# A change to a kernel

A Trainium2 kernel in raw Bass. Each change is traced through the code before it is run; then its result is given, and at the end why.

## The inputs

From the reference program:

~~~python
D_MODEL = 1024
BATCH = 1
SEQ = 512
DEPTH = 1
N_META = 16
BLOCK = 128
PAD = BLOCK - N_META
CHUNK = 64
HG_HEADS = D_MODEL // 128
HG_DK = 128
HG_DV = 128
HG_KDIM = HG_HEADS * HG_DK
HG_WIDTH = HG_HEADS * HG_DV
DA_HEADS = D_MODEL // 128
DA_D = 64
DA_WIDTH = DA_HEADS * 2 * DA_D
ROPE_DIM = DA_D // 4
ROPE_THETA = 500000.0
EPS = 1e-6
PROJ_SIZES = (HG_KDIM, HG_KDIM, HG_WIDTH, HG_WIDTH,
              DA_WIDTH, DA_WIDTH, DA_WIDTH, DA_WIDTH, D_MODEL, D_MODEL)
PROJ_WIDTH = sum(PROJ_SIZES)
kernel_name = "hgrn2_diffattn_gated_hybrid"
_drawn_inputs = setup_inputs
def setup_inputs(seed: int = 0) -> dict:
    key = jax.random.key(seed)
    ks = jax.random.split(key, 14)
    f32 = jnp.float32
    nrm = lambda k, shape, s: jax.random.normal(k, shape, f32) * s
    return {
        "x": nrm(ks[0], (BATCH, SEQ, D_MODEL), 1.0),
        "meta_tokens": nrm(ks[1], (N_META, D_MODEL), 1.0),
        "norm_g": 1.0 + nrm(ks[2], (DEPTH, D_MODEL), 0.02),
        "w_in": nrm(ks[3], (DEPTH, D_MODEL, PROJ_WIDTH), D_MODEL ** -0.5),
        "hg_lb_logits": nrm(ks[4], (DEPTH + 1, HG_KDIM), 0.5),
        "hg_norm_g": 1.0 + nrm(ks[5], (DEPTH, HG_DV), 0.02),
        "da_lambda": nrm(ks[6], (DEPTH, 4, DA_D), 0.1),
        "da_norm_g": 1.0 + nrm(ks[7], (DEPTH, 2 * DA_D), 0.02),
        "w_branch_a": nrm(ks[8], (DEPTH, HG_WIDTH, D_MODEL), HG_WIDTH ** -0.5),
        "w_branch_b": nrm(ks[9], (DEPTH, DA_WIDTH, D_MODEL), DA_WIDTH ** -0.5),
        "w_out": nrm(ks[10], (DEPTH, D_MODEL, D_MODEL), D_MODEL ** -0.5),
        "final_g": 1.0 + nrm(ks[11], (D_MODEL,), 0.02),
    }
def setup_inputs(seed=0):
    import zlib
    import numpy as np
    out = dict(_drawn_inputs(seed))
    spreads = {}
    factors = {'norm_g': 3.44, 'hg_norm_g': 8.0, 'da_norm_g': 8.0, 'final_g': 2.827}
    for name, (base, spread) in spreads.items():
        noise = np.random.default_rng([zlib.crc32(name.encode()), seed]).standard_normal(out[name].shape)
        drawn = base * np.exp(spread * noise) if base else spread * noise
        out[name] = __import__('jax').numpy.asarray(drawn.astype(out[name].dtype))
    for name, factor in factors.items():
        out[name] = (out[name] * factor).astype(out[name].dtype)
    return out
~~~

## The kernel

This version passes the check below. Parts that the changes do not touch are left out, as marked.

~~~python
from dataclasses import dataclass
import numpy as np
import concourse.bass as bass
from concourse import mybir
F32 = mybir.dt.float32
F32R = mybir.dt.float32r
BF16 = mybir.dt.bfloat16
U8 = mybir.dt.uint8
ALU = mybir.AluOpType
ACT = mybir.ActivationFunctionType
AX = mybir.AxisListType
P = 128
D = 1024
# ... lines 14 to 17 left out
HEADS = D // P
# ... lines 19 to 36 left out
SLOT_OF = (0, 2, 3, 1)
SETS = 2
UNITS = 4
PARTS = 7
PAIRS = ((HI, HZ), (AV, AZ), (HF, HQ), (AK, AQ))
PAIRS_A_HEAD = len(PAIRS)
PART_ORDER = (0, 1, 4, 5, 3, 6, 2)
T_ORDER = (1, 5, 2, 4)
BY_VECTOR = (0, 1, 5, 6)
BY_DMA = (3, 2, 4)
FIRST = 2 * UNITS
UNITS_END = FIRST + 2 * UNITS
GATES = KT - 2
HEAD_PAIRS = PAIRS_A_HEAD * HEADS - 2
ALL_PAIRS = HEAD_PAIRS + GATES
B0 = UNITS_END + PARTS * ALL_PAIRS + PART_ORDER.index(4) + 1
OPENED = 2 * UNITS
LOWS_OPENED = UNITS + 1
ORDER = [(d, 0) for d in range(4)] + [(d, 1) for d in range(4)] + [(d, j) for d in range(4, KT) for j in range(2)]
BRANCH_UNITS = len(ORDER)
ALL_UNITS = BRANCH_UNITS + 8
Y_BANKS = ((1, 0, 2, 3), (4, 5, 6, 7))
OUT_BANKS = ((1, 4, 0, 5), (2, 6, 3, 7))
SLOTS_FIRST = 8 * UNITS + 4 * PARTS - 2
SLOTS_A_HEAD = 2 * PARTS * PAIRS_A_HEAD
HG_STEPS = ["l1", "l2", "l4", "l8", "l16", "l32", "l64", "keys", "values", "sums", "out", "turn"]
AT_STEPS = ["s0", "s1", "values", "t0", "s2", "a0", "t1", "a1", "t2", "s3", "a2", "t3", "a3", "turn"]
HG, AT = len(HG_STEPS), len(AT_STEPS)
FIRST_HG_AT = dict(zip(HG_STEPS, (2, 6, 10, 14, 17, 20, 23, 27, 29, 31, 35, 51)))
FIRST_AT_AT = dict(zip(AT_STEPS, (16, 16, 28, 31, 32, 34, 34, 36, 37, 40, 43, 48, 50, 57)))
HG_AT = dict(zip(HG_STEPS, (2, 7, 11, 14, 18, 22, 25, 28, 30, 33, 35, 52)))
AT_AT = dict(zip(AT_STEPS, (26, 26, 28, 33, 33, 35, 35, 37, 37, 39, 42, 46, 48, 55)))
@dataclass(frozen=True)
class Pair:
    q: object
# ... lines 72 to 81 stand in the diff
    bias = np.zeros((P, SEQ), np.float32)
    bias[:, SEQ - P:] = np.where(k <= q, np.float32(0), np.float32(NEG))
    masks = np.zeros((P, len(LEVELS), 2, 2, P // 2), np.uint8)
    s = np.arange(P)[:, None]
    j = np.arange(P // 2)[None, :]
    for i, m in enumerate(LEVELS):
        for back in range(2):
            t = (j // m) * 2 * m + m * (1 - back) + j % m
            masks[:, i, back, :, :] = ((s // (2 * m) == t // (2 * m)) & ((s // m) % 2 == back))[:, None, :]
    half = ROPE_DIM // 2
    inv = np.float32(ROPE_THETA) ** (-np.arange(half, dtype=np.float32) * np.float32(2.0) / np.float32(ROPE_DIM))
    ang = np.arange(TOK, dtype=np.float32)[None, :] * inv.astype(np.float32)[:, None]
    cos, sin = np.cos(ang), np.sin(ang)
    rope = np.zeros((P, 2, TOK), np.float32)
    rope[:, 0, :] = 1.0
    for c in (0, DA_D):
        rope[c:c + half, 0], rope[c + half:c + ROPE_DIM, 0] = cos, cos
        rope[c:c + half, 1], rope[c + half:c + ROPE_DIM, 1] = -sin, sin
    return {"c_ident": ident, "c_bias": bias, "c_masks": masks, "c_rope": rope}
def build(nc, x, meta_tokens, norm_g, w_in, lb_logits, hg_norm_g, da_lambda, da_norm_g,
          w_branch_a, w_branch_b, w_out, final_g, c_ident, c_bias, c_masks, c_rope, out):
    x = x.rearrange("b s d -> (b s) d")
    out = out.rearrange("b s d -> (b s) d")
    def at(name, shape, dt, offset):
        size = int(np.prod(shape[1:])) * {BF16: 2, U8: 1}.get(dt, 4)
        return nc.alloc_sbuf_tensor_at(name, shape, dt, offset=offset), offset + (size + 31) // 32 * 32
    base = SCRATCH + 128
    uT_hi, o = at("uT_hi", [P, KT, TOK], F32R, base)
    uT_lo, o = at("uT_lo", [P, KT, TOK], F32R, o)
    t_hi, o = at("t_hi", [P, 4, KT // 2, SEQ // 2], F32R, o)
    t_raw, _ = at("t_raw", [P, 4, KT // 2, SEQ // 2], F32, o)
    t_lo, o = at("t_lo", [P, 4, KT // 2, SEQ // 2], F32R, o)
    w_raw, o = at("w_raw", [P, 2 * SETS, UNIT], F32, o)
    w_sum, o = at("w_sum", [P, SETS, BLK], F32, o)
    w_hi, o = at("w_hi", [P, UNIT_SLOTS, UNIT], F32R, o)
# ... lines 117 to 168 left out
    rows_in, o2 = at("rows_in", [2 * HEADS + 2, P], F32, o2)
# ... lines 170 to 184 left out
    lbt = cols(2 * HEADS + 2)
    f_mul, f_neg, f_add, e_0, e_1, e_m = (cols(HEADS) for _ in range(6))
# ... lines 187 to 208 left out
    pair_lo = {j: sem(f"pair_lo{j}") for j in range(PARTS)}
    part_neg = {j: sem(f"part_neg{j}") for j in BY_DMA}
# ... lines 211 to 217 left out
    part_added = {j: sem(f"part_added{j}") for j in BY_DMA}
# ... lines 219 to 222 left out
    t2_sum, t4_sum = sem("t2_sum"), sem("t4_sum")
    oahi_ready, oalo_ready = sem("oahi_ready"), sem("oalo_ready")
    v_pre, a_pre, g_pre, pe_pre = sem("v_pre"), sem("a_pre"), sem("g_pre"), sem("pe_pre")
    x_half = sem("x_half")
    u_ready_hi, u_ready_lo = sem("u_ready_hi"), sem("u_ready_lo")
    x_squared, x_ms, x_rstd, x_normed, x_turned = (sem(n) for n in (
        "x_squared", "x_ms", "x_rstd", "x_normed", "x_turned"))
    sec_taken = sem("sec_taken")
    dve_own = sem("dve_own")
    k_ready, lvl_ready, lvl_taken = sem("k_ready"), sem("lvl_ready"), sem("lvl_taken")
    hg_done, at_done = sem("hg_done"), sem("at_done")
    ktok_ready, va_ready, st_ready = sem("ktok_ready"), sem("va_ready"), sem("st_ready")
    vb_ready = sem("vb_ready")
    rotated, rothi_ready = sem("rotated"), sem("rothi_ready")
    o_squared, ms_ready, rstd_ready, on_ready, og_ready = (sem(n) for n in (
        "o_squared", "ms_ready", "rstd_ready", "on_ready", "og_ready"))
    rope_ready, gate_ready, th_ready = sem("rope_ready"), sem("gate_ready"), sem("th_ready")
    meta_scored, scores_seen = sem("meta_scored"), sem("scores_seen")
    nb_ready, exp_done, p_ready, pT_ready = sem("nb_ready"), sem("exp_done"), sem("p_ready"), sem("pT_ready")
    y_taken, m_sum, mhi_ready, mlo_ready = (sem(n) for n in ("y_taken", "m_sum", "mhi_ready", "mlo_ready"))
    o_done, o_taken, o_sq, o_half, o_gained, o_ms, o_rstd, y_left, y_right = (sem(n) for n in (
        "o_done", "o_taken", "o_sq", "o_half", "o_gained", "o_ms", "o_rstd", "y_left", "y_right"))
    def used(pr, j):
        return UNITS_END + PARTS * pr.q + PART_ORDER.index(j) + 1 + (PARTS if j == 4 else 0)
    def blk(a, i):
        return a[:, i // 2, i % 2 * BLK:(i % 2 + 1) * BLK]
    def part_at(a, j):
        return blk(a, PART_ORDER.index(j))
    def raw_at(r):
        return w_raw[:, r, :]
    def part_src(pr, j):
        a_1, a_2 = raw_at(2 * pr.set), raw_at(2 * pr.set + 1)
        return (a_1[:, 0:BLK], w_sum[:, pr.set, :], a_2[:, 0:BLK], a_1[:, BLK:], a_2[:, BLK:], a_1[:, 0:BLK],
                a_1[:, BLK:])[j]
    def sets_done(pr):
# ... lines 258 to 266 stand in the diff
        if free is not None:
            act.wait_ge(w_used, free)
        act.activation(w_hi[:, slot, :], raw_at(r), ACT.Copy).then_inc(hi_ready, 1)
        if negate:
            act.activation(w_lo[:, slot, :], raw_at(r), ACT.Copy, scale=-1.0).then_inc(unit_neg, 1)
    def unit_lo(eng, n, r, slot, ready):
        eng.wait_ge(hi_ready, n)
        eng.tensor_tensor(w_lo[:, slot, :], raw_at(r), w_hi[:, slot, :].bitcast(F32), ALU.subtract).then_inc(ready, 1)
    def part_hi(act, pr, *js):
        for j in js:
            if j == 5:
                act.wait_ge(sum2_made, pr.q + 1)
            elif j == 6:
                act.wait_ge(sum4_made, pr.q + 1)
            elif j == 1:
                act.wait_ge(s1_added[pr.set], sets_done(pr))
            elif j == 2:
                act.wait_ge(s3_added[pr.set], sets_done(pr))
            elif j == 4:
                act.wait_ge(late_loaded[pr.set], sets_done(pr))
            else:
# ... lines 288 to 294 stand in the diff
            dve.wait_ge(pair_hi[j], pr.q + 1)
            dve.tensor_tensor(part_at(w_lo, j), part_src(pr, j), part_at(w_hi, j).bitcast(F32), ALU.subtract) \
                .then_inc(pair_lo[j], 1)
    def sum_2(dve, pr):
        dve.wait_ge(s1_added[pr.set], sets_done(pr))
        dve.wait_ge(s3_added[pr.set], sets_done(pr))
        dve.wait_ge(*low_done(pr, 0))
        a_11 = raw_at(2 * pr.set)[:, 0:BLK]
        dve.tensor_tensor(a_11, w_sum[:, pr.set, :], a_11, ALU.add).then_inc(sum2_made, 1)
    def sum_4(dve, pr):
        dve.wait_ge(*low_done(pr, 3))
        dve.wait_ge(sum2_made, pr.q + 1)
        a_1 = raw_at(2 * pr.set)
        dve.tensor_tensor(a_1[:, BLK:], a_1[:, 0:BLK], a_1[:, BLK:], ALU.add).then_inc(sum4_made, 1)
    def walk(t, at_e, *dims):
        return bass.AP(t.tensor, t.offset + at_e, [list(t.ap[0])] + [list(d) for d in dims])
    HALF = SEQ // 2
    def backwards(a, k):
        return walk(a[:, k, :], META + HALF + P - 1, (P, CH // 2), (-1, P))
    def first_half(t, m):
        return walk(t, 0, (HALF + m, 2), (2 * m, HALF // (2 * m)), (1, m))
    def second_half(t, m):
        return walk(t, m, (HALF - m, 2), (2 * m, HALF // (2 * m)), (1, m))
    def hg(h, step):
        return HG * (h + 1) + HG_STEPS.index(step) + 1
    def atn(h, step):
        return AT * (h + 1) + AT_STEPS.index(step) + 1
    def s_from(b):
        return n_keys(0) if b == 1 else 0
    def n_keys(b):
        return META + (b + 1) * P
    def gates_at(d):
        if d == 0:
            return kk[:, META:TOK], walk(q_1[:, 0, :], 0, (1, SEQ))
        if d == 1:
# ... lines 330 to 332 left out
    with block:
        @block.sync
        def _(sp):
# ... lines 336 to 339 left out
            def load_pair(pr, before, h, cols):
                sp.wait_ge(pair_lo[6], before.q + 1)
# ... lines 342 to 362 left out
            def loads_of_head(h, last):
                for p in range(PAIRS_A_HEAD):
# ... lines 365 to 376 left out
            sp.dma_start(rows_in[0:2 * HEADS, :], lb_logits.rearrange("r (h p) -> (r h) p", p=P)) \
                .then_inc(rows_ready, 16)
            sp.dma_start(rows_in[2 * HEADS:2 * HEADS + 1, :], hg_norm_g).then_inc(rows_ready, 16)
            sp.dma_start(rows_in[2 * HEADS + 1:2 * HEADS + 2, :], da_norm_g).then_inc(rows_ready, 16)
# ... lines 381 to 404 left out
            with sp.Fori(0, HEADS - 2) as i:
                loads_of_head(i + 1, False)
            loads_of_head(HEADS - 1, True)
            for n in range(GATES):
                before = gate_pair(n - 2) if n >= 2 else pair_of(HEADS - 1, n + 2)
                load_pair(gate_pair(n), before, n + 2, (GA, GB))
            sp.dma_start(g_fin[:, :], final_g.rearrange("(a n) -> a n", a=1).to_broadcast([P, D])) \
                .then_inc(xres_loaded, 16)
            for u, (d, j) in enumerate(ORDER):
                if u < 4:
                    before = gate_pair(GATES - 2 + u // 2)
                    sp.wait_ge(pair_lo[6], before.q + 1)
# ... lines 417 to 426 left out
                    load(u % 4, w_out[4 * half + c:4 * half + c + 1, :, :])
                if half == 0:
                    for i in range(CH):
                        sp.dma_start(x_res[:, i, :], x[i * P:(i + 1) * P, :]).then_inc(xres_loaded, 16)
            for i in range(CH):
                sp.wait_ge(y_right, i + 1)
                sp.dma_start(out[i * P:(i + 1) * P, 512:], y_out[:, i, 512:]).then_inc(right_stored, 16)
            sp.wait_ge(left_stored, 16 * CH)
            sp.wait_ge(right_stored, 16 * CH)
        @block.gpsimd
        def _(pool):
            pool.memset(half_neg, -0.5).then_inc(g_pre, 1)
            for tail in (pT[:, CH, :], v_b[:, CH, :], v_a[:, CH, :], k_tok[:, CH - 1, :]):
                pool.memset(tail, 0.0).then_inc(g_pre, 1)
            pool.wait_ge(g_pre, 1)
            for n, i in enumerate(X_ORDER):
                m = P if i < CH else META
                pool.wait_ge(x_ms, n + 1)
                pool.tensor_tensor(rstd[0:m, i:i + 1], ms[0:m, i:i + 1], half_neg[0:m, 0:1], ALU.pow) \
                    .then_inc(x_rstd, 1)
            def add_unit(n, r, slot):
                pool.wait_ge(unit_neg, n + 1)
                pool.sem_inc(adds_begun, 1)
                pool.dma_start(w_lo[:, slot, :], raw_at(r), accum_op=ALU.add).then_inc(unit_added[n], 16)
            def add_s3(pr):
                r = 2 * pr.set
                pool.wait_ge(w_loaded[r], 16 * pr.loads)
                pool.wait_ge(w_loaded[r + 1], 16 * pr.loads)
                pool.sem_inc(adds_begun, 1)
                pool.dma_start(raw_at(r + 1)[:, 0:BLK], raw_at(r)[:, 0:BLK], accum_op=ALU.add) \
                    .then_inc(s3_added[pr.set], 16)
            def add_s1(pr):
                pool.wait_ge(base_loaded[pr.set], sets_done(pr))
                pool.wait_ge(late_loaded[pr.set], sets_done(pr))
                pool.sem_inc(adds_begun, 1)
                pool.dma_start(w_sum[:, pr.set, :], raw_at(2 * pr.set + 1)[:, BLK:], accum_op=ALU.add) \
                    .then_inc(s1_added[pr.set], 16)
            def add_part(pr, j):
                pool.wait_ge(part_neg[j], pr.q + 1)
                pool.sem_inc(adds_begun, 1)
                pool.dma_start(part_at(w_lo, j), part_src(pr, j), accum_op=ALU.add).then_inc(part_added[j], 16)
            def rstd_pow(n):
                pool.wait_ge(ms_ready, n)
                pool.tensor_tensor(rstd[:, 0:CH], ms[:, 0:CH], half_neg[:, 0:CH], ALU.pow).then_inc(rstd_ready, 1)
            def head(h):
                p_0, p_1_, p_2, p_3 = (pair_of(h, p) for p in range(PAIRS_A_HEAD))
                for pr, after, ahead in ((p_0, p_1_, p_2), (p_1_, p_2, p_3)):
                    add_part(pr, 4)
                    add_part(after, 3)
                    add_s3(ahead)
                    add_part(after, 2)
                    add_s1(ahead)
                second_half_of(h)
            def second_half_of(h):
                p_2, p_3, p_4, p_5 = (pair_of(h, 2), pair_of(h, 3), pair_of(h + 1, 0), pair_of(h + 1, 1))
                add_part(p_2, 4)
                rstd_pow(2 * h + 1)
                add_s3(p_4)
# ... lines 485 to 491 stand in the diff
                add_part(p_4, 2)
                add_s1(p_5)
            add_unit(0, 1, 1)
            add_unit(1, 2, 2)
            add_unit(2, 3, 3)
            p_2, p_3 = pair_of(0, 2), pair_of(0, 3)
            add_s3(p_2)
            add_s1(p_2)
            add_part(p_2, 3)
            add_s3(p_3)
            add_part(p_2, 2)
            add_s1(p_3)
# ... lines 504 to 515 stand in the diff
            pool.drain()
            for t in range(CH):
                pool.wait_ge(o_ms, t + 1)
                pool.tensor_tensor(rstd[:, t:t + 1], ms[:, t:t + 1], half_neg[:, 0:1], ALU.pow).then_inc(o_rstd, 1)
        @block.tensor
        def _(pe):
            def three(dst, w, rhs, start, stop):
                pe.matmul(dst, w[0], rhs[0], start=start, stop=False, skip_group_check=True)
                pe.matmul(dst, w[0], rhs[1], start=False, stop=False, skip_group_check=True)
                return pe.matmul(dst, w[1], rhs[0], start=False, stop=stop, skip_group_check=True)
            def turn_x(n):
                i = X_ORDER[n]
                if n == 0:
                    pe.wait_ge(x_half, 1)
                else:
                    pe.wait_ge(x_normed, n + 1)
                if i == CH:
                    pe.wait_ge(v_pre, 1)
                elif n > 2:
                    pe.wait_ge(u_ready_lo, n - 2)
                for k in range(KT):
                    if i == CH:
                        t = pe.transpose(bank(3)[:, k * META:(k + 1) * META], x_in[0:META, CH, k * P:(k + 1) * P],
                                         ident[0:META, 0:META])
                    else:
                        if (n, k) == (0, KT // 2):
                            pe.wait_ge(x_normed, 1)
                        t = pe.transpose(bank(4 + 2 * (i % 2) + k // 4)[:, (k % 4) * P:(k % 4 + 1) * P],
                                         x_in[:, i, k * P:(k + 1) * P], ident[:, :])
                t.then_inc(x_turned, 1)
            def recurrent_out(s, b):
                if s == 1:
                    t = bank(2)[:, b * HALF:(b + 1) * HALF]
                else:
                    t = ps[:, b, b * META:META + HALF]
# ... lines 551 to 585 left out
            def part(pr, j, half, meta):
                from_ = 0 if meta else META
                if half == 0:
                    pe.wait_ge(*low_done(pr, j))
                    if j == 0 and not (isinstance(pr.q, int) and pr.q == 0):
                        pe.wait_ge(c11_taken, pr.q)
                    elif j == 1 and not (isinstance(pr.q, int) and pr.q == 0):
# ... lines 593 to 615 left out
            def skipped(pr, j):
                if isinstance(pr.q, int) and (pr.q, j) == (0, 1):
                    return 1
                return PART_ORDER.index(4) if isinstance(pr.q, int) and (pr.q, j) == (ALL_PAIRS - 1, 4) else 0
# ... lines 620 to 642 left out
            pe.transpose(bank(3)[:, 256:256 + 2 * HEADS + 2], rows_in[:, :], ident[0:2 * HEADS + 2, 0:2 * HEADS + 2]) \
# ... lines 644 to 655 left out
            def level(h, e):
# ... lines 657 to 670 left out
                if e == 7:
                    if isinstance(h, int) and h == 0:
# ... lines 673 to 702 left out
            def outputs(h):
                pe.wait_ge(st_ready, h + 1)
                if not (isinstance(h, int) and h == 0):
# ... lines 706 to 768 left out
            def values_ready(h, branch):
                if isinstance(h, int) and h == 0:
# ... lines 771 to 813 left out
            def head(h, last):
                for t in range(SLOTS_A_HEAD):
# ... lines 816 to 819 left out
                    else:
                        pr = pair_of(h, p - 1) if p > 0 else pair_of(h - 1, PAIRS_A_HEAD - 1)
# ... lines 822 to 824 left out
            with pe.Fori(0, HEADS - 2) as i:
                head(i + 1, False)
            head(HEADS - 1, True)
            for n in range(GATES):
                if n == 0:
                    pe.wait_ge(og_ready, 2 * HEADS + 1)
                    pe.wait_ge(nb_ready, 4 * HEADS)
                for j in PART_ORDER:
                    for half in range(2):
                        if j != 4:
                            part(gate_pair(n), j, half, False)
                        elif n > 0:
                            part(gate_pair(n - 1), j, half, False)
                        else:
                            part(pair_of(HEADS - 1, PAIRS_A_HEAD - 1), j, half, False)
            for half in range(2):
                part(gate_pair(GATES - 1), 4, half, False)
# ... lines 842 to 884 left out
        def _(act):
# ... lines 886 to 977 left out
            def seed(pr, normed=None):
# ... lines 979 to 981 left out
                if not (isinstance(pr.q, int) and pr.q < 2):
# ... lines 983 to 1058 left out
                pr = pair_of(h, p)
                act.wait_ge(w_used, used(pr, 4))
                src = chain_of(pr)
                if p < 2:
                    act.wait_ge(og_ready, 2 * h + 1 + p)
                    act.activation((gate_a, gate_b)[p][:, 0:HALF], src, ACT.Copy).then_inc(c21_taken, 1)
                elif last:
                    gate_21(p - 2, pr)
                elif p == 2:
                    act.activation(q_1[:, 0:CH // 2, 0:P], src.rearrange("p (c t) -> p c t", t=P), ACT.Copy) \
                        .then_inc(c21_taken, 1)
                else:
                    act.activation(qT[:, 0:HALF], src, ACT.Copy).then_inc(c21_taken, 1)
            def tanh_z(h, branch):
                q = pair_of(h, branch).q
                act.wait_ge(c21_taken, q + 1)
                act.wait_ge(c22_out, q + 1)
                act.wait_ge(gate_ready, 2 * h + 2 + branch)
                act.activation(th_z[:, :], (gate_a, gate_b)[branch][:, :], ACT.Tanh, scale=0.5).then_inc(th_ready, 1)
            def keys_out(h):
                act.wait_ge(hg_done, hg(h, "keys"))
                act.activation(k_tok[:, 0:CH - 1, :].rearrange("p c d -> p (c d)"), bank(B_A)[:, 0:(CH - 1) * P],
                               ACT.Copy)
                act.activation(k_tok[0:META, CH - 1, :], bank(B_A)[0:META, (CH - 1) * P:], ACT.Copy) \
                    .then_inc(ktok_ready, 1)
            def k_rest(h):
                act.wait_ge(c12_out, pair_of(h, 2).q + 1)
                act.wait_ge(c11_taken, pair_of(h, 2).q + 1)
                act.activation(kk[:, META + HALF:], kk[:, META + HALF:], ACT.Tanh, scale=0.5).then_inc(k_tanh, 1)
                act.wait_ge(k_tanh, h + 2)
                f_of(h + 1)
            def first_head():
                p_2, p_3, p_4 = pair_of(0, 2), pair_of(0, 3), pair_of(1, 0)
                unit_hi(act, 2, 2, 2, FIRST, True)
                t_high(3, t4_sum, 2)
# ... lines 1094 to 1104 stand in the diff
                part_hi(act, p_2, 5)
                values_out(0, B_T, v_b, at_done, atn(0, "values"), vb_ready)
                values_out(0, B_A, v_a, hg_done, hg(0, "values"), va_ready)
                take_first(7)
                part_hi(act, p_2, 2)
                probs_out(0, 0)
                part_hi(act, p_2, 6)
                t_high(2, t3_sum, 3)
                seed(p_2)
                part_hi(act, p_3, 0)
                exps(0, 2)
                probs_out(0, 1)
                part_hi(act, p_2, 4)
                save_p1(p_2)
                square(0, 0, B_OUT, hg_done, hg(0, "out"))
                part_hi(act, p_3, 1)
                save_p50(p_2)
                probs_out(0, 2)
                part_hi(act, p_3, 5)
                c_11(0, 2, False)
                part_hi(act, p_3, 3)
                norm(0, 0, B_OUT)
                exps(0, 3)
                part_hi(act, p_3, 2)
                seed(p_3, 1)
                part_hi(act, p_4, 0)
                k_rest(0)
                probs_out(0, 3)
                part_hi(act, p_3, 6)
                save_p1(p_3)
                part_hi(act, p_3, 4)
                square(0, 1, B_A, at_done, atn(0, "a3"))
                save_p50(p_3)
                c_21(0, 2, False)
                part_hi(act, p_4, 1)
# ... lines 1140 to 1142 left out
            def head(h, last):
                p_0, p_1_, p_2, p_3 = (pair_of(h, p) for p in range(PAIRS_A_HEAD))
# ... lines 1145 to 1147 left out
                part_hi(act, p_1_, 0)
                save_p1(p_0)
                part_hi(act, p_0, 4)
                part_hi(act, p_1_, 1)
# ... lines 1152 to 1155 left out
                part_hi(act, p_1_, 3, 5, 2)
                seed(p_1_)
                part_hi(act, p_2, 0)
                save_p1(p_1_)
                part_hi(act, p_1_, 6, 4)
                c_21(h, 0, last)
                save_p50(p_1_)
# ... lines 1163 to 1198 left out
                part_hi(act, p_3, 6)
                probs_out(h, 3)
                part_hi(act, p_3, 4)
                part_hi(act, p_4, 1)
                c_21(h, 2, last)
                if last:
                    gate_rest(0, p_2)
                square(h, 1, B_A, at_done, atn(h, "a3"))
                save_p50(p_3)
                part_hi(act, p_4, 5)
                c_11(h, 3, last)
                part_hi(act, p_4, 3)
                norm(h, 1, B_A)
                part_hi(act, p_4, 2)
            first_head()
            with act.Fori(0, HEADS - 2) as i:
                head(i + 1, False)
            head(HEADS - 1, True)
            def branch_hi(u):
                raw = u % 4
                loads = gate_pair(GATES - 1).loads + 1 + u // 4
                if u < UNIT_SLOTS:
                    free = B0 if u == 3 else UNITS_END + PARTS * (ALL_PAIRS - 1) + min(2 * SLOT_OF[u] + 2, PARTS)
                else:
                    free = B0 + 2 * (u - UNIT_SLOTS) + 2
                unit_hi(act, raw, loads, SLOT_OF[raw], free)
            def split_hi(branch, e):
                hi, full = ((oa_hi, oa), (ob_hi, ob))[branch]
                act.activation(hi[:, 2 * e:2 * e + 2, :], full[:, 2 * e:2 * e + 2, :], ACT.Copy).then_inc(oahi_ready, 1)
            for n in range(GATES):
                pr = gate_pair(n)
                before = gate_pair(n - 1) if n > 0 else pair_of(HEADS - 1, 3)
                more = gate_pair(n + 1) if n + 1 < GATES else None
                seed(pr)
# ... lines 1233 to 1242 stand in the diff
                    part_hi(act, more, 5)
                gate_rest(n + 1, before)
                gate_11(n + 2, pr)
                if more:
                    part_hi(act, more, 3)
                    if n < 4:
                        act.wait_ge(og_ready, 2 * HEADS + 2)
                        split_hi(0, n)
                    part_hi(act, more, 2)
                else:
                    for u in range(3):
                        branch_hi(u)
            gate_21(KT - 1, gate_pair(GATES - 1))
            gate_rest(KT - 1, gate_pair(GATES - 1))
            branch_hi(3)
            for e in range(4):
                split_hi(1, e)
            def merge_hi(d):
                act.wait_ge(m_sum, d + 1)
                act.activation(m_hi[:, d, :], t_m[:, 0, :], ACT.Copy, scale=0.5).then_inc(mhi_ready, 1)
            for u, (d, j) in enumerate(ORDER):
                branch_hi(u + 4)
                if j == 1:
                    merge_hi(d)
            for u in range(BRANCH_UNITS + 4, ALL_UNITS):
                branch_hi(u)
            def square_out(j, t):
                act.wait_ge(o_taken, CH * j + t + 1)
                if j + t > 0:
                    act.wait_ge(o_sq, CH * j + t)
                act.activation(y_sq[:, :], y_out[:, t, 512 * j:512 * (j + 1)], ACT.Square,
                               accum_out=(ss, ss2)[j][:, t:t + 1]).then_inc(o_sq, 1)
            def finish_left(t):
                act.wait_ge(o_gained, t + 1)
# ... lines 1277 to 1287 left out
        def _(dve):
# ... lines 1289 to 1334 left out
            pre(dve.tensor_copy(lbt, bank(3)[:, 256:256 + 2 * HEADS + 2]))
# ... lines 1336 to 1348 left out
            pre(dve.tensor_tensor(e_m, lbt[:, 0:HEADS], lbt[:, HEADS:2 * HEADS], ALU.max))
            dve.wait_ge(v_pre, 4)
            pre(dve.tensor_tensor(e_0, lbt[:, 0:HEADS], e_m, ALU.subtract))
            pre(dve.tensor_tensor(e_1, lbt[:, HEADS:2 * HEADS], e_m, ALU.subtract))
            pre(dve.tensor_scalar(gain_a, lbt[:, 2 * HEADS:2 * HEADS + 1], 0.5, None, ALU.mult))
            pre(dve.tensor_scalar(gain_b, lbt[:, 2 * HEADS + 1:2 * HEADS + 2], 0.5 * (1.0 - LAM_INIT), None, ALU.mult))
# ... lines 1355 to 1389 left out
            def opening(h, mark, chain):
                if isinstance(h, int) and h == 0:
# ... lines 1392 to 1456 left out
            def head(h, last):
# ... lines 1458 to 1480 left out
                def c_12(p):
                    pr = pair_of(h, p)
                    if p == 0:
                        dve.wait_ge(hg_done, hg(h - 1, "values"))
                        dst = walk(vT_a[:, :], META + HALF + P - 1, (P, CH // 2), (-1, P))
                    elif p == 1:
                        dve.wait_ge(at_done, atn(h - 1, "t0"))
                        dst = vT_b[:, META + HALF:]
                    elif last:
                        dst = gates_at(p - 2)[0][:, HALF:]
                    elif p == 2:
                        dst = walk(kk[:, :], META + HALF + P - 1, (P, CH // 2), (-1, P))
                    else:
                        dst = kT[:, META + HALF:]
                    if p == 2:
                        dve.wait_ge(hg_done, hg(h, "keys"))
                    elif p == 3:
                        dve.wait_ge(at_done, atn(h, "s3"))
                    c12(pr, dst)
                def gate(branch):
# ... lines 1501 to 1503 left out
                    z = bank(2) if isinstance(h, int) and h == 0 else g
# ... lines 1505 to 1611 left out
                p_0, p_1_, p_2, p_3 = (pair_of(h, p) for p in range(PAIRS_A_HEAD))
# ... lines 1613 to 1634 left out
                def first():
# ... lines 1636 to 1654 left out
                    gate(0)
                    take_level(4)
                    masked(0)
                    masked(1)
                    next_level(16)
                    probs(0)
                    take_level(5)
                    next_level(32)
                    part_lo(dve, p_2, 0)
                    take_level(6)
                    part_lo(dve, p_2, 1)
                    next_level(64)
                    take_level(7)
                    probs(1)
                    sum_2(dve, p_2)
                    t3_hi()
                    part_lo(dve, p_2, 5)
                    t3_add()
                    sum_4(dve, p_2)
                    t3_take()
                    gate(1)
                    states()
                    masked(2)
                    part_lo(dve, p_2, 6)
                    t_low(2, 4)
                    part_lo(dve, p_3, 0)
                    probs(2)
                    t_low(3, 3)
                    norm_sum(0)
                    part_lo(dve, p_3, 1)
                    sum_2(dve, p_3)
                    part_lo(dve, p_3, 5)
                    masked(3)
                    c_12(2)
                    c_22(2)
                    probs(3)
# ... lines 1691 to 1696 stand in the diff
                    part_lo(dve, p_4, 1)
                    c_12(3)
                    sum_2(dve, p_4)
                    next_keys()
                    gated(1)
                    part_lo(dve, p_4, 5)
                def steady():
                    c_22(3, True)
                    sum_4(dve, p_0)
                    turn_pairs(kT[:, :], 0)
                    next_level(1)
                    part_lo(dve, p_0, 6)
                    add_pairs(kT[:, :]).then_inc(rotated, 1)
# ... lines 1710 to 1723 stand in the diff
                    next_level(8)
                    turn_pairs(qT[:, :], META)
                    sum_4(dve, p_1_)
                    take_level(4)
                    next_level(16)
                    part_lo(dve, p_1_, 6)
                    add_pairs(qT[:, :]).then_inc(rotated, 1)
                    take_level(5)
                    next_level(32)
                    part_lo(dve, p_2, 0)
                    rotated_lo(1).then_inc(rope_ready, 1)
                    take_level(6)
                    next_level(64)
                    part_lo(dve, p_2, 1)
                    take_level(7)
                    c_12(1)
                    c_22(1)
                    masked(0)
                    masked(1)
                    sum_2(dve, p_2)
                    gate(0)
                    sum_4(dve, p_2)
                    probs(0)
                    part_lo(dve, p_2, 5)
                    probs(1)
                    states()
                    masked(2)
                    part_lo(dve, p_2, 6)
                    part_lo(dve, p_3, 0)
                    sum_2(dve, p_3)
                    probs(2)
                    part_lo(dve, p_3, 1)
                    norm_sum(0)
                    part_lo(dve, p_3, 5)
                    gate(1)
                    c_12(2)
                    masked(3)
                    c_22(2)
                    probs(3)
                    sum_4(dve, p_3)
# ... lines 1764 to 1769 stand in the diff
                        opening(h + 1, mark, chain)
                    part_lo(dve, p_4, 5)
                    gated(0)
                    c_12(3)
                    if not last:
                        next_keys()
                    gated(1)
                if isinstance(h, int) and h == 0:
                    first()
                else:
                    steady()
                assert count[0] <= OWN, count
                if count[0] < OWN:
                    dve.sem_inc(dve_own, OWN - count[0])
            head(0, False)
            with dve.Fori(0, HEADS - 2) as i:
                head(i + 1, False)
            head(HEADS - 1, True)
            def branch_lo(u):
                unit_lo(dve, OPENED + u + 1, u % 4, SLOT_OF[u % 4], lo_ready)
            def split_lo(branch, e):
                lo, full, hi = ((oa_lo, oa, oa_hi), (ob_lo, ob, ob_hi))[branch]
                two = slice(2 * e, 2 * e + 2)
                dve.wait_ge(oahi_ready, 4 * branch + e + 1)
                dve.tensor_tensor(lo[:, two, :], full[:, two, :], hi[:, two, :].bitcast(F32), ALU.subtract) \
                    .then_inc(oalo_ready, 1)
            for n in range(GATES):
                pr = gate_pair(n)
                before = gate_pair(n - 1) if n > 0 else pair_of(HEADS - 1, 3)
                more = gate_pair(n + 1) if n + 1 < GATES else None
                c22(before, gates_at(n + 1)[1][:, HALF:])
                if n == 0:
                    sum_4(dve, pr)
# ... lines 1803 to 1822 stand in the diff
            for e in range(4):
                split_lo(1, e)
            def merge(d):
                if d > 0:
                    dve.wait_ge(mlo_ready, d)
                dve.wait_ge(g_tanh, d + 1)
                for b in range(2):
                    if b == 1:
                        dve.wait_ge(w_used, B0 + 2 * ORDER.index((d, 1)) + 2)
                    else:
                        dve.wait_ge(w_used, B0 + 2 * ORDER.index((d, 0)) + 2)
                    dve.scalar_tensor_tensor(t_m[:, b, :], gates_at(d)[b], 1.0, bank(Y_BANKS[b][d % 4]),
                                             ALU.add, ALU.mult).then_inc(y_taken, 1)
                dve.wait_ge(y_taken, 2 * d + 2)
                dve.tensor_tensor(t_m[:, 0, :], t_m[:, 0, :], t_m[:, 1, :], ALU.add).then_inc(m_sum, 1)
            def merge_lo(d):
                dve.wait_ge(mhi_ready, d + 1)
                dve.scalar_tensor_tensor(m_lo[:, d, :], t_m[:, 0, :], 0.5, m_hi[:, d, :].bitcast(F32),
                                         ALU.mult, ALU.subtract).then_inc(mlo_ready, 1)
            for u, (d, j) in enumerate(ORDER):
                branch_lo(u + 4)
                if j == 1:
                    merge(d)
                    merge_lo(d)
            for u in range(BRANCH_UNITS + 4, ALL_UNITS):
                branch_lo(u)
            dve.wait_ge(xres_loaded, 16 * (CH + 1))
            def add_x(j, t):
                if (j, t) == (0, CH - 1):
                    dve.wait_ge(w_used, B0 + 2 * (BRANCH_UNITS + 4))
                else:
                    dve.wait_ge(o_done, t + 1 if j == 0 else CH + t)
                dve.tensor_tensor(y_out[:, t, 512 * j:512 * (j + 1)], bank(OUT_BANKS[j][t]),
                                  x_res[:, t, 512 * j:512 * (j + 1)], ALU.add).then_inc(o_taken, 1)
            def gain_left(t):
# ... lines 1858 to 1899 left out
~~~

## The check

Each version is built for the chip and then run in the instruction-level simulator with its race detector on. The run must end, and the outputs must be finite and agree with the reference within bounds. A version can fail by a data race, a semaphore race, a deadlock, NaN or inf, wrong values, a read of memory that it has not written, or a refusal by the build. The simulator fills memory that was never written with NaN and refuses most reads of bytes that still belong to an earlier tile. The race detector takes semaphore waits and drains, with what follows from them, as order. Queue order serves between TensorE's matmuls and transposes, except in the row-tile case below; on another engine it does not order a compute instruction's write after an earlier compute instruction's read, whatever the distance. It also counts as data races, when nothing orders them, two engines on one PSUM bank and 32-partition quadrant, reads included; two matmuls from different row tiles of one tiling mode into one bank and quadrant; and two Pool instructions in which different Q7 cores both read or both write the same 16 partitions, the cores being counted from each operand's start partition. A wait on an engine's compute instruction covers its earlier compute instructions. Most reads of SBUF or PSUM bytes last written under another tensor's name are refused, padding included.

## Change 1, to the kernel above

~~~diff
--- before.py
+++ after.py
@@ -72,10 +72,15 @@
     set: int
     loads: object
     gate: int = 0
+    fours: object = 0
+    adds: object = 0
 def pair_of(h, p):
-    return Pair(PAIRS_A_HEAD * h - 2 + p, p % 2, 2 * h + 2 + p // 2)
+    q, loads = PAIRS_A_HEAD * h - 2 + p, 2 * h + 2 + p // 2
+    if p % PAIRS_A_HEAD == PAIRS_A_HEAD - 1:
+        return Pair(q, p % 2, loads, 0, h + 1 + p // PAIRS_A_HEAD)
+    return Pair(q, p % 2, loads, 0, 0, (PAIRS_A_HEAD - 1) * h + p - 1)
 def gate_pair(n):
-    return Pair(HEAD_PAIRS + n, n % 2, 2 * HEADS + 2 + n // 2, n)
+    return Pair(HEAD_PAIRS + n, n % 2, 2 * HEADS + 2 + n // 2, n, HEADS + n + 1)
 def constants():
     ident = np.eye(P, dtype=np.float32)
     q, k = np.arange(P)[:, None], np.arange(P)[None, :]
@@ -258,9 +263,14 @@
         return 16 * (pr.loads - 2)
     def chain_of(pr):
         return bank(B_CHAIN[pr.set])[:, 0:HALF]
+    def by_dma(pr, j):
+        no_four = isinstance(pr.fours, int) and pr.fours == 0
+        return j in BY_DMA and pr.gate == 0 and (j != 4 or no_four)
     def low_done(pr, j):
         if j in BY_VECTOR:
             return pair_lo[j], pr.q + 1
+        if j == 4:
+            return (part_added[j], 16 * pr.adds) if by_dma(pr, j) else (pair_lo[j], pr.fours)
         return (pair_lo[j], pr.gate) if pr.gate else (part_added[j], 16 * (pr.q + 1))
     def unit_hi(act, r, loads, slot, free, negate=False):
         act.wait_ge(w_loaded[r], 16 * loads)
@@ -288,7 +298,7 @@
                 act.wait_ge(w_loaded[2 * pr.set], 16 * pr.loads)
             act.wait_ge(w_used, used(pr, j) - PARTS)
             act.activation(part_at(w_hi, j), part_src(pr, j), ACT.Copy).then_inc(pair_hi[j], 1)
-            if j in BY_DMA and not pr.gate:
+            if by_dma(pr, j):
                 act.activation(part_at(w_lo, j), part_src(pr, j), ACT.Copy, scale=-1.0).then_inc(part_neg[j], 1)
     def part_lo(dve, pr, *js):
         for j in js:
@@ -485,7 +495,6 @@
                 add_part(p_3, 3)
                 add_s1(p_4)
                 add_part(p_3, 2)
-                add_part(p_3, 4)
                 rstd_pow(2 * h + 2)
                 add_part(p_4, 3)
                 add_s3(p_5)
@@ -504,12 +513,11 @@
             second_half_of(0)
             with pool.Fori(0, HEADS - 1) as i:
                 head(i + 1)
-            add_part(gate_pair(0), 4)
             for n in range(2, GATES):
                 add_s3(gate_pair(n))
                 add_s1(gate_pair(n))
             for j in BY_DMA:
-                pool.wait_ge(part_added[j], 16 * (HEAD_PAIRS + 1))
+                pool.wait_ge(part_added[j], 16 * (3 * HEADS - 2 if j == 4 else HEAD_PAIRS + 1))
             for r in range(SETS):
                 pool.wait_ge(s3_added[r], sets_done(gate_pair(GATES - SETS + r)))
                 pool.wait_ge(s1_added[r], sets_done(gate_pair(GATES - SETS + r)))
@@ -1094,11 +1102,12 @@
                 unit_hi(act, 3, 2, 3, 2, True)
                 rotated_hi(0, 0)
                 take_first(4)
-                part_hi(act, p_2, 0, 1)
+                part_hi(act, p_2, 0)
                 rotated_hi(0, 1)
                 take_first(5)
                 exps(0, 0)
                 exps(0, 1)
+                part_hi(act, p_2, 1)
                 take_first(6)
                 part_hi(act, p_2, 3)
                 keys_out(0)
@@ -1233,10 +1242,10 @@
                 part_hi(act, pr, 6)
                 if more:
                     part_hi(act, more, 0)
+                part_hi(act, pr, 4)
                 save_p1(pr)
                 if more:
                     part_hi(act, more, 1)
-                part_hi(act, pr, 4)
                 gate_21(n + 1, before)
                 save_p50(pr)
                 if more:
@@ -1691,6 +1700,7 @@
                     sum_4(dve, p_3)
                     part_lo(dve, p_4, 0)
                     part_lo(dve, p_3, 6)
+                    part_lo(dve, p_3, 4)
                     norm_sum(1)
                     gated(0)
                     opening(h + 1, mark, chain)
@@ -1710,14 +1720,14 @@
                     next_level(2, 0)
                     part_lo(dve, p_1_, 0, 1)
                     take_level(1)
-                    sum_2(dve, p_1_)
                     dve.wait_ge(lvl_taken, 7 * h + 1)
                     rotated_lo(0)
                     take_level(2)
                     q_given()
                     next_level(4)
+                    sum_2(dve, p_1_)
+                    c_12(0)
                     swap_pairs(qT[:, :])
-                    c_12(0)
                     c_22(0)
                     take_level(3)
                     part_lo(dve, p_1_, 5)
@@ -1764,6 +1774,7 @@
                     part_lo(dve, p_4, 0)
                     sum_2(dve, p_4)
                     part_lo(dve, p_3, 6)
+                    part_lo(dve, p_3, 4)
                     part_lo(dve, p_4, 1)
                     norm_sum(1)
                     if not last:
@@ -1803,20 +1814,19 @@
                 part_lo(dve, pr, 6)
                 if more:
                     part_lo(dve, more, 0)
+                part_lo(dve, pr, 4)
+                if 0 < n < 5:
+                    split_lo(0, n - 1)
+                if more:
                     sum_2(dve, more)
-                    part_lo(dve, more, 1)
-                if n > 0:
-                    part_lo(dve, pr, 4)
-                if more:
-                    part_lo(dve, more, 5, 3)
-                    sum_4(dve, more)
+                    part_lo(dve, more, 1, 5)
                 c12(pr, gates_at(n + 2)[0][:, HALF:])
                 if more:
+                    part_lo(dve, more, 3)
+                    sum_4(dve, more)
                     part_lo(dve, more, 2)
                 else:
                     branch_lo(0)
-                if n < 4:
-                    split_lo(0, n)
             c22(gate_pair(GATES - 1), gates_at(KT - 1)[1][:, HALF:])
             for u in range(1, UNIT_SLOTS):
                 branch_lo(u)
~~~

### Trace

1. Hunks in diff order.
- `Pair` gains `fours` and `adds`. `pair_of` fills `fours` for the fourth pair of a head and `adds` for the others. `gate_pair` gets `fours = HEADS + n + 1`.
- New `by_dma`. `low_done` for part 4 now returns `part_added[4]` at `16 * pr.adds` or `pair_lo[4]` at `pr.fours`.
- `part_hi` writes the negated copy and increments `part_neg[j]` only when `by_dma`.
- Pool: `add_part(p_3, 4)` and `add_part(gate_pair(0), 4)` are removed, and the closing wait on `part_added[4]` becomes 16*(3*HEADS-2).
- Act, first head: `part_hi(p_2, 1)` moves after `exps(0, 1)`.
- Act, gates: `part_hi(pr, 4)` moves ahead of `save_p1`.
- DVE, first head: `part_lo(p_3, 4)` is added.
- DVE, steady: `sum_2(p_1_)` and `c_12(0)` move, and `part_lo(p_3, 4)` is added.
- DVE, gates: `part_lo(pr, 4)` covers n = 0 too; `split_lo`, `sum_2`, and parts 1, 5, 3 are reordered.

2. Indices. q = 4h-2+p. Head 0: p_2 q=0, p_3 q=1. Head 1: q=2,3,4,5. `fours` for p=3 is h+1: head 0 gives 1, head 1 gives 2, head 7 gives 8. Gate n gives 9+n, so 9 to 14. DVE increments `pair_lo[4]` once per p_3 (8 times) and then once per gate (6 times), so the counts agree. `adds` = 3h+p-1: head 0 p_2 gives 1; head 1 gives 2, 3, 4; head 7 p_2 gives 22. The closing Pool wait uses 3*8-2 = 22, which agrees.

3. Does `by_dma` select correctly inside a `Fori`? For h = i+1, p_0 to p_2 get the literal `fours` 0, so `no_four` is true. For p_3 it is either a non-int expression or a positive int, so `no_four` is false. For gate 0 `fours` is 9, so part 4 goes to Vector while parts 3 and 2 stay with DMA. The Pool side for those is `add_part(p_4, 3)` and `add_part(p_4, 2)` with p_4 = `pair_of(8, 0)`, q = 30, which is `HEAD_PAIRS`. Their totals stay 31. Selection is as intended.

4. Now the semaphore between Act and Pool. Producer: `if by_dma(pr, j): act.activation(... scale=-1.0).then_inc(part_neg[j], 1)`. Consumer: `pool.wait_ge(part_neg[j], pr.q + 1)` in `add_part`, which no hunk touches. For j = 3 and 2 every q up to 30 increments, so q+1 fits. For j = 4 the fourth pairs no longer increment. Does q+1 still match?
- Head 0 p_2, q=0: `part_neg[4]` reaches 1, Pool waits for 1. It passes.
- Head 0 p_3, q=1: no increment, no Pool add.
- Head 1 p_0, q=2: Act raises `part_neg[4]` to 2, but `add_part(p_0, 4)` waits for 3.

The wait is one short; the count of DMA pairs is `adds` = 2, and the wait asks for q+1 = 3.

5. Can a later increment supply the third? The next `by_dma` part 4 is head 1 p_1, q=3, from `part_hi(act, p_1_, 6, 4)`. It first runs `act.wait_ge(w_used, used(pr, j) - PARTS)`. With UNITS_END = 16 and `PART_ORDER.index(4)` = 2, used(p_1, 4) = 16 + 21 + 3 + 7 = 47, less 7 is 40. And used(p_0, 4) = 16 + 14 + 3 + 7 = 40. So Act waits until TensorE has used p_0's part 4.

TensorE, in `part(pr, 4, 0, ...)`, begins with `pe.wait_ge(*low_done(pr, j))`, which for p_0 is `part_added[4] >= 16 * 2`. The first 16 came from head 0 p_2; the second 16 comes only from `add_part(p_0, 4)`, the very DMA held behind `part_neg[4] >= 3`.

6. The circle: Pool waits for Act's negated copy of p_1 part 4; Act waits for TensorE past p_0 part 4; TensorE waits for Pool's DMA. Each is an in-order stream: Pool issues the add after its wait, and Act reaches p_1 part 4 only in program order. The body of `w_used`'s increments is in left-out lines, but `used` states the count, and part 4 of p_0 precedes the 40th. The printed code has no other increment of `part_neg[4]`. The debugging page of the Trainium skill names an unsatisfiable set of semaphore waits as a usual kernel hang; this is one.

7. Does anything fail before head 1? The new DVE `part_lo(p_3, 4)` in head 0 waits `pair_hi[4] >= 2`. Act still increments `pair_hi[4]` for every pair, and Act's own `w_used` wait lies behind that increment, so the old w_lo part 4 is already consumed. TensorE then waits `pair_lo[4] >= 1`. That is ordered.

The raw source of part 4, `a_2[:, BLK:]`, is reloaded by SP after waits in left-out lines; `pair_lo[6]` alone does not cover the later `part_lo(p_3, 4)`. Those lines may use `low_done`, and nothing printed decides it.

8. The first-head move of `part_hi(p_2, 1)`: DVE runs `probs(0)` before `part_lo(p_2, 0)` and `part_lo(p_2, 1)`, and `exps(0, 0)` and `exps(0, 1)` wait on scores made earlier. Their bodies are left out, but no printed line there needs part 1 first.

9. Steady-state moves: `sum_2(p_1_)` now follows `next_level(4)`; it needs `s1_added`, `s3_added` and `low_done(p_1_, 0)`. Act's `part_hi(p_1_, 3, 5, 2)` waits for the sum, merely later. In the gates, `sum_4(more)` follows `part_lo(more, 3)`, as `low_done(more, 3)` needs. `split_lo(0, n-1)` runs for n = 1 to 4, so four pieces remain and their order against `oahi_ready` holds. Operands of `sum_2`, `sum_4`, `part_lo` and `split_lo` are SBUF slices of the forms already used, legal for Vector.

10. Weighing: the shortfall in `part_neg[4]` is certain on every schedule and stops head 1, at its first pair. The unseen reload guard is only possible. Forecast: the run stops with Pool, Act and TensorE waiting on one another, a deadlock.

Verdict before the run: it deadlocks (chance of passing: 3 in 100).

### Result

The version deadlocked.

~~~text
DeadlockException: Deadlock detected!
simulate(): machine quiescent with 5 timeline(s) still parked — deadlock:
  Core 0: ACT waits for DVE, DVE waits for PL, PL waits for ACT.
  The program has branches, so an instruction said to be still to come may never run.
  Core 0: ACT is stuck at I-4149 (RegisterAlu, just before kernel.py:300): sum4_made (Sem121) is 3 and must be >= 4. DVE I-5423 (TensorTensor, kernel.py:318) adds 1 on each pass of its loop, and DVE is stuck in that loop at I-5559; 13 more instructions would add to it.
  Core 0: DVE is stuck at I-5559 (EventSemaphore, just before kernel.py:318): part_added3 (Sem152) is 48 and must be >= 64. PL I-563 (DMACopy, kernel.py:477) would add 16, but comes 3 instructions after I-559, where PL is stuck; 3 more instructions would add to it.
  Core 0: PL is stuck at I-559 (EventSemaphore, just before kernel.py:477): part_neg4 (Sem138) is 2 and must be >= 3. ACT I-4075 (Activation, kernel.py:302) adds 1 on each pass of its loop, and ACT is stuck in that loop at I-4149; 5 more instructions would add to it.
  Core 0: PE is stuck at I-1605 (EventSemaphore, just before kernel.py:531): part_added4 (Sem154) is 16 and must be >= 32. PL I-560 (DMACopy, kernel.py:477) would add 16, but comes 1 instruction after I-559, where PL is stuck; 2 more instructions would add to it.
  Core 0: SP is stuck at I-258 (EventSemaphore, just before kernel.py:368): part_added4 (Sem154) is 16 and must be >= 32. PL I-560 (DMACopy, kernel.py:477) would add 16, but comes 1 instruction after I-559, where PL is stuck; 2 more instructions would add to it.
~~~

## Trying a fix

Step 4 found it: Pool parks at `part_neg4` 2 of 3, so `part_added4` stays 16 of 32 for PE and SP. Step 6's circle closes earlier: DVE lacks `part_added3` (48 of 64), ACT `sum4_made` (3 of 4). Only `add_part` counts part 4 by `q`.

~~~diff
--- before.py
+++ after.py
@@ -473,5 +473,5 @@
                     .then_inc(s1_added[pr.set], 16)
             def add_part(pr, j):
-                pool.wait_ge(part_neg[j], pr.q + 1)
+                pool.wait_ge(part_neg[j], pr.adds if j == 4 else pr.q + 1)
                 pool.sem_inc(adds_begun, 1)
                 pool.dma_start(part_at(w_lo, j), part_src(pr, j), accum_op=ALU.add).then_inc(part_added[j], 16)
~~~

Pool's part 4 waits become 1 for head 0 and 2, 3, 4 for head 1, ending at 22, the number of increments by Act and of DMAs in the closing wait. Parts 3 and 2 keep `q + 1`. Printed calls of `add_part` with part 4 all take pairs with canonical `adds`. The risk lies in what the deadlock hid: the moved vector work, the new `part_lo(p_3, 4)` and left-out reload guards. A pass is likelier than not. Chance of passing: 80 in 100.

The patched version passed the check.

The pass confirms that the count was the fault and that no second one that this check reports hid behind it; the patched version was not run on a chip. The patch cures it and gives up nothing. "Only `add_part` counts part 4 by `q`" is false: `part_lo` waits for `pair_hi[j]` at `pr.q + 1`, rightly. `pair_of(0, 4).adds` is 3 while `pair_of(1, 0).adds` is 2, a trap for later calls. No hunk ran alone.

## Why change 1 failed

The rule, from the code and the message, is that a wait needs a count that its producer can still reach. Before the change Act incremented `part_neg[4]` for every pair that the Pool added, with none skipped, so `q + 1` was that count. The Trainium skill's debugging page lists unsatisfiable waits as a cause of hangs, so a chip would hang too (not run).

The trace in hindsight. Step 4 decided it: the shortfall in `part_neg[4]` is what the message reports for the Pool.

The circle was drawn wrongly. Step 6 says "Act waits for TensorE past p_0 part 4", and step 10 names "Pool, Act and TensorE waiting on one another". Act is parked earlier, at part 6, and the circle is Act, DVE, Pool; TensorE is stuck outside it. Step 5's arithmetic (47, 40) holds, yet describes a wait that Act had not reached.

Step 7's reload doubt rested on left-out lines. SP stuck on `part_added4` shows that it waits for part 4 of a DMA pair; for a fourth pair a wait on `pair_lo[4]` is only likely. Step 8 also rested on left-out bodies. The patched version's pass clears both in the simulator only.

To carry over. When a change makes some iterations skip a semaphore increment, recount every wait on that semaphore, including those in functions the diff leaves alone, against the increments still reachable before it.
